# A change to a kernel

A Trainium2 kernel in raw Bass. Each change is traced through the code before it is run; then its result is given, and at the end why.

## The inputs

From the reference program:

~~~python
D_MODEL = 1024
BATCH = 1
SEQ = 128
DEPTH = 2
DEC_BATCH = 1
DEC_SEQ = 512
PAST_LEN = 128
GRID_W = 64
RMS_EPS = 1e-6
F32 = jnp.float32
DN_HEADS = 4
DN_DK = 128
DN_DV = 128
DN_W = DN_HEADS * DN_DK
DN_CONV = 5
DN_CHUNK = 64
DA_HEADS = 4
DA_DH = 64
DA_DV = 2 * DA_DH
DA_QK = DA_HEADS * 2 * DA_DH
DA_V = DA_HEADS * DA_DV
Q_BLOCK = 128
ROPE_BASE = 10000.0
HY_W = 512
HY_SHORT = 3
HY_BANDS = 8
HY_EMB = 1 + 2 * HY_BANDS
HY_ORDER = 64
HY_FAST_DECAY = 0.3
HY_SLOW_DECAY = 1.5
HY_TARGET = 1e-2
N_BRANCH = 3
D_FF = ((8 * D_MODEL // 3 + 255) // 256) * 256
COL_SIZES = (DN_W, DN_W, DN_W, 2 * DN_HEADS, 2 * DN_HEADS, DN_W,
             DA_QK, DA_QK, DA_V, 3 * HY_W, N_BRANCH * D_MODEL)
N_IN = sum(COL_SIZES)
kernel_name = 'hybrid_diffusion_deltanet_diffattn_hyena_step'
~~~

The reference program's inputs, by name, type and shape:

~~~text
x_prompt: float32 [1, 128, 1024]
x_sample: float32 [1, 512, 1024]
cache_k: float32 [1, 2, 4, 128, 128]
cache_v: float32 [1, 2, 4, 128, 128]
state_dn: float32 [1, 2, 2, 4, 128, 128]
c: float32 [1, 1024]
c_ctx: float32 [1024]
norm1_g: float32 [2, 1024]
norm2_g: float32 [2, 1024]
w_mod: float32 [2, 1024, 6144]
b_mod: float32 [2, 6144]
w_in: float32 [2, 1024, 8208]
dn_conv_w: float32 [2, 5, 1536]
dn_a_log: float32 [2, 2, 4]
dn_dt_bias: float32 [2, 2, 4]
dn_norm_g: float32 [2, 128]
da_lambda: float32 [2, 4, 64]
da_subln_g: float32 [2, 128]
hy_conv_w: float32 [2, 3, 1536]
hy_conv_b: float32 [2, 1536]
hy_w1: float32 [2, 17, 64]
hy_b1: float32 [2, 64]
hy_freq: float32 [2, 64]
hy_w2: float32 [2, 64, 64]
hy_b2: float32 [2, 64]
hy_w3: float32 [2, 64, 512]
hy_d: float32 [2, 512]
w_br_a: float32 [2, 512, 1024]
w_br_b: float32 [2, 512, 1024]
w_br_c: float32 [2, 512, 1024]
w_out: float32 [2, 1024, 1024]
w_ffn_in: float32 [2, 1024, 5632]
w_ffn_out: float32 [2, 2816, 1024]
final_g: float32 [1024]
~~~

## The kernel

This version passes the check below. Parts that the changes do not touch are left out, as marked.

~~~python
from contextlib import ExitStack
import math
import numpy as np
import concourse.bass as bass
from concourse import mybir
from concourse.alu_op_type import AluOpType as ALU
F32 = mybir.dt.float32
F32R = mybir.dt.float32r
ACT = mybir.ActivationFunctionType
AX_X = mybir.AxisListType.X
P = 128
D = 1024
KC = D // P
DEPTH = 2
NS, NP = 512, 128
NT = NS + NP
NCH = NT // P
H = 4
# ... lines 19 to 22 left out
PADW = 648
CW = NS + 2 + NP
NLEV = 7
# ... lines 26 to 28 left out
RAW = 4
HI = 2
UNIT = 1024
# ... lines 32 to 37 left out
PHASE_AT, UNITS, SPLITS = {}, 0, 0
# ... lines 39 to 44 left out
def offsets(parts):
    at, out = 0, {}
    for name, width in parts:
        out[name] = (at, at + width)
# ... lines 49 to 55 stand in the diff
CON, N_CON = offsets([
    ("ident", P), ("ones", P), ("tri", 2 * P), ("big", 2 * P), ("perm", P), ("levels", NLEV * 2 * P),
    ("final_g", KC), ("cond", KC * 2), ("b_first", 16)])
ROPE, N_ROPE = offsets([("cos", NS), ("sin", NS)])
HYC, N_HYC = offsets([("z", NT), ("deltas", 512), ("ndist", NCH)])
N_FWD = 4 * L_S + L_P
N_INV = 6 * NS + 2 * NP
class Turns:
# ... lines 64 to 77 left out
    def at(self, phase, name, layer, step=0):
        bank, base, k, per = self.where[phase, name]
        ahead = FIRST_FILLS if bank == "GP" else 0
        return bank, layer * self.total[bank] + step * per + (ahead + base + k + 1)
def tile_fills(prefix, tiles):
    return [f for t in range(tiles) for f in ((f"{prefix}{t}_a", ("G0", "GP")[t % 2]),
# ... lines 84 to 90 stand in the diff
        for g, _, _ in GROUPS:
            names += [f"D{lev}_{g}"] if lev < NLEV - 1 else []
            names += [f"E{lev}_{g}"]
# ... lines 94 to 99 stand in the diff
PLAN = [
# ... lines 101 to 106 stand in the diff
    ("attn", H, [("rot_q", "M0"), ("rot_k", "M1")]
     + [f for qb in range(4) for f in
        [(f"S{m}_{qb}{part}", SCORE_BANKS[(2 * qb + m) % 3][part == "b"]) for m in range(2) for part in "ab"]
        + [(f"T4_{qb}", "M4"), (f"T1_{qb}", "M4")]]
     + [("S_p0", "M0"), ("S_p1", "M2"), ("T_p", "M4"), ("o_s", "M1"), ("o_p", "M3"), ("oss_s", "M0"),
        ("oss_p", "M2"), ("mod", "GP")]),
# ... lines 113 to 126 left out
FIRST_FILLS = FIRST_MOD // RAW
# ... lines 128 to 131 left out
        self.sem, self.per = sem, per
    def at(self, step, k):
        return step * self.per + k
def trunk_program(nc, W, PARAMS, CONSTS, ROPES, HYCS, FWD, INV, X, Y, KNEW, VNEW, SNEW):
    ctx = ExitStack()
    with ctx:
# ... lines 138 to 140 left out
        place = {}
# ... lines 142 to 147 left out
        def rounded(name, room, col, cols):
            return nc.alloc_sbuf_tensor_at(name, [P, cols], F32R, offset=place[room] + 4 * col)
# ... lines 150 to 152 left out
        whi_ = sb("whi_room", HI * UNIT)
        big = sb("big", 16 * PADW + 12 * NT)
        outs = sb("outs", 12 * NT)
        par = sb("par", N_PAR)
        con = sb("con", N_CON)
# ... lines 158 to 162 left out
        sc = sb("sc", 4352)
# ... lines 164 to 179 left out
        PA = big[:, 0:16 * PADW].rearrange("p (i t) -> p i t", t=PADW)
# ... lines 181 to 185 left out
        def pr(name, rows=P):
            a, b = PAR[name]
            return par[0:rows, a:b]
        def cn(name, rows=P):
            a, b = CON[name]
            return con[0:rows, a:b]
        def cut(tensor, at, *shape):
            n = int(np.prod(shape))
            v = tensor[:, at:at + n]
            if len(shape) == 2:
                v = v.rearrange("p (a b) -> p a b", a=shape[0])
            if len(shape) == 3:
                v = v.rearrange("p (a b c) -> p a b c", a=shape[0], b=shape[1])
            return v
        ident, ones = cn("ident"), cn("ones")
        tri = cn("tri").rearrange("p (d n) -> p d n", d=2)
        bigm = cn("big").rearrange("p (d n) -> p d n", d=2)
# ... lines 203 to 209 stand in the diff
        ktok = cut(big, PB0 + 4864, NCH, P)
        vtok = cut(big, PB0 + 5504, NCH, P)
        oacc = cut(big, PB0 + 6144, NCH, P)
        t1 = cut(big, PB0 + 6784, 2, P)
        S = cut(big, PB0 + 7040, 2, P)
        DT = cut(big, PB0, 10, P)
        AT = cut(big, PB0 + 1280, 10, P)
        kd = cut(big, PB0 + 2560, 10, P)
        snew = cut(big, PB0 + 3840, 8, P)
        X_ = cut(outs, 4 * NT, 10, P)
# ... lines 220 to 226 stand in the diff
        gcum = cut(col, 80, *tok5)
        ngc = cut(col, 120, *tok5)
# ... lines 229 to 235 left out
        orn = cut(col, 408, NCH)
        epsc = cut(small, 0, 4)
# ... lines 238 to 243 left out
        gh = cut(small, 48, NCH, 2)
# ... lines 245 to 277 left out
        pair_g = ctx.enter_context(nc.psum_tensor("ps_G01", [P, 1024], F32))
        pair_h = ctx.enter_context(nc.psum_tensor("ps_GPM4", [P, 1024], F32))
        pair0 = ctx.enter_context(nc.psum_tensor("ps_M01", [P, 1024], F32))
        pair1 = ctx.enter_context(nc.psum_tensor("ps_M23", [P, 1024], F32))
# ... lines 282 to 333 left out
        conv_done = sig_("conv_done", 3)
        silu_done = sig_("silu_done", 3)
        rq_ready = sig_("rq_ready", 1)
        qk_ready = sig_("qk_normalised", 1)
        tok_ready = sig_("tok_ready", 1)
# ... lines 339 to 388 left out
        def turn(phase, name, layer, step=0):
            b, n = TURNS.at(phase, name, layer, step)
            return bank[b], filled[b], freed[b], n
        def unit_no(phase, k, layer, step):
            return layer * UNITS + step * len(PHASE_AT[phase][2]) + (FIRST_MOD + PHASE_AT[phase][0] + k)
# ... lines 394 to 399 stand in the diff
            sp.dma_start(con[:, :], CONSTS).then_inc(consts_in, 16)
            rv = ring[:, :].rearrange("p (s n) -> p s n", s=RAW)
# ... lines 402 to 414 left out
        def _(pe):
            def raw_unit(number_k, slot):
                pe.wait_ge(landed[slot], number_k)
# ... lines 418 to 440 left out
            def fill(phase, name, layer, step=0):
                ap, fl, fr, n = turn(phase, name, layer, step)
                pe.wait_ge(fr, n)
                return ap, fl
# ... lines 445 to 460 left out
            def sum_squares(phase, layer, src, k_count, wait):
# ... lines 462 to 476 left out
            with pe.Fori(0, DEPTH) as L:
# ... lines 478 to 491 left out
                ap, fl = fill("ba", "cum", L)
                gflat = col[:, 40:80]
# ... lines 494 to 499 stand in the diff
                        return fill("delta", name, L, hd)
# ... lines 501 to 533 stand in the diff
                        return cv[:, j, at:at + P]
                    for j, name in ((1, "KK_s"), (0, "QK_s")):
                        ap, fl = f(name)
# ... lines 537 to 549 left out
                    for lev in range(1, NLEV):
                        for g, first, n in G3:
                            pe.wait_ge(al_ready.sem, al_ready.at(Q, 3 * lev + g + 1))
                            if lev == 1:
                                pe.wait_ge(x0_ready.sem, x0_ready.at(Q, g + 1))
                            else:
                                pe.wait_ge(x_ready.sem, x_ready.at(Q, 3 * (lev - 2) + g + 1))
# ... lines 557 to 561 left out
                        for g, first, n in G3:
                            pe.wait_ge(p_ready.sem, p_ready.at(Q, 3 * (lev - 1) + g + 1))
                            if lev > 1:
                                pe.wait_ge(xt_ready.sem, xt_ready.at(Q, 3 * (lev - 1) + g + 1))
# ... lines 566 to 588 left out
                    for step in range(4):
# ... lines 590 to 603 left out
                        for d in range(2):
                            c = step if d == 0 else 3 - step
                            pe.wait_ge(vn_ready.sem, vn_ready.at(Q, 2 + 2 * step + d + 1))
                            ap, fl = f(f"o{step}_{'fb'[d]}")
                            m = pe.matmul(ap[:, 0:P], DT[:, 4 * d + c, :], vn[:, d, :], start=True, stop=True)
# ... lines 609 to 614 stand in the diff
                    for c in range(4):
                        m = pe.transpose(ap[:, c * P:(c + 1) * P], oacc[:, c, :], ident)
                    m.then_inc(fl, 1)
                    ap, fl = f("oT_p")
                    pe.transpose(ap[:, 0:P], oacc[:, 4, :], ident).then_inc(fl, 1)
# ... lines 620 to 623 left out
                for s in range(2):
                    parts("V", 2 * s, L, 0)
                    parts("V", 2 * s + 1, L, 0)
                    slot = (PHASE_AT["V"][0] + 2 * s) % RAW
# ... lines 628 to 641 left out
                with pe.Fori(0, H) as hd:
                    Q = L * H + hd
                    def f(name):
                        return fill("attn", name, L, hd)
# ... lines 646 to 652 left out
                    def transposed(qb):
# ... lines 654 to 659 left out
                        pe.transpose(ap[:, 0:P], aa[:, qb % 2, 4 * P:5 * P], ident).then_inc(fl, 1)
# ... lines 661 to 680 left out
                    pe.transpose(ap[:, P:2 * P], kall[:, NT:NT + P], ident).then_inc(fl, 1)
# ... lines 682 to 738 left out
                for j in range(4):
# ... lines 740 to 745 left out
                    pe.transpose(ap[:, 0:P], ov[:, 8 + j, NS:NT], ident).then_inc(fl, 1)
# ... lines 747 to 784 left out
                for g, (first, n) in enumerate(F_GROUPS):
# ... lines 786 to 788 left out
                    pe.wait_ge(act_ready, L * (FT // 2) + ((first + n) // 2))
# ... lines 790 to 794 left out
        def _(act):
            def drained(phase, name, layer, step=0, unit=None):
                ap, fl, fr, n = turn(phase, name, layer, step)
                if unit is None:
                    act.wait_ge(fl, n)
                else:
                    act.wait_ge(*unit_filled(phase, unit, layer, step))
                return ap, fr
            def read_tile(phase, name, t, layer, step, unit, dst_s, dst_p, func=ACT.Copy):
                _, fr_b = drained(phase, name + "_b", layer, step, unit)
                _, _, fr_a, _ = turn(phase, name + "_a", layer, step)
                nc.scalar.activation(dst_s, over_banks[t % 2][:, 0:NS], func).then_inc(fr_a, 1)
                nc.scalar.activation(dst_p, over_banks[t % 2][:, NS:NT], func).then_inc(fr_b, 1)
# ... lines 808 to 813 stand in the diff
                    nc.scalar.activation(hv[:, k, :], xv[:, k, :], ACT.Square).then_inc(sq_ready.sem, 1)
            def rms_root(phase, layer, k):
                ap, fr = drained(phase, "ss_s", layer)
                nc.scalar.activation(rstd[:, 0:NS], ap, ACT.Sqrt, bias=epsc[:, 0:1], scale=1.0 / D).then_inc(fr, 1)
                ap, fr = drained(phase, "ss_p", layer)
# ... lines 819 to 821 left out
            def round_tiles(layer, src, acts, sem_, value0=None):
                for k in range(len(src)):
                    nc.scalar.activation(acts[0][k], src[k], ACT.Copy).then_inc(sem_, 1)
            htiles = [hv[:, k, :] for k in range(KC)]
            def shift(layer, k0, mod_at):
                for k in range(KC):
                    act.wait_ge(hnorm.sem, hnorm.at(layer, k0 + k + 1))
                    nc.scalar.activation(hv[:, k, 0:NS], hv[:, k, 0:NS], ACT.Identity,
                                         bias=modv[:, mod_at + k, 0:1])
                    nc.scalar.activation(hv[:, k, NS:NT], hv[:, k, NS:NT], ACT.Identity,
                                         bias=modv[:, mod_at + k, 1:2])
                act.drain()
            with act.Fori(0, DEPTH) as L:
# ... lines 835 to 857 left out
                nc.scalar.activation(tmpd, tmpd, ACT.Ln, bias=1.0)
                act.drain().then_inc(sp_ready.sem, 1)
                act.wait_ge(cums.sem, cums.at(L, 1))
                nc.scalar.activation(egc, gcum, ACT.Exp)
# ... lines 862 to 867 stand in the diff
                        return drained("delta", name, L, hd)
                    for g, first, n in G3:
                        ap, fr = f(["R_f", "R_b", "R_p"][g])
                        for c in range(n):
                            d = g if g < 2 else c
                            ch = c if g < 2 else 4
                            m = nc.scalar.activation(DT[:, first + c, :], ap[:, c * P:(c + 1) * P], ACT.Exp,
# ... lines 875 to 901 stand in the diff
                    nc.scalar.activation(vtok[:, 0:4, :], ap.rearrange("p (a b) -> p a b", a=4), ACT.Copy).then_inc(fr, 1)
                    ap, fr = f("tok_p")
                    nc.scalar.activation(ktok[:, 4, :], ap[:, 0:P], ACT.Copy)
                    nc.scalar.activation(vtok[:, 4, :], ap[:, P:2 * P], ACT.Copy).then_inc(fr, 1)
                    act.drain().then_inc(tok_ready.sem, 1)
                    for g, first, n in G3:
                        ap, fr = f(f"X0_{GROUPS[g][0]}")
                        nc.scalar.activation(X_[:, first:first + n, :], ap[:, 0:n * P].rearrange("p (a b) -> p a b", a=n),
                                             ACT.Copy).then_inc(fr, 1)
                        act.drain().then_inc(x0_ready.sem, 1)
                    for lev in range(1, NLEV):
                        for g, first, n in G3:
                            ap, fr = f(f"P{lev}_{GROUPS[g][0]}")
                            nc.scalar.activation(PS[:, first:first + n, :],
# ... lines 916 to 921 stand in the diff
                                             scale=beta[:, 4, bass.ds(hd + 4 * d, 1)]).then_inc(fr, 1)
                        act.drain().then_inc(vn_ready.sem, 1)
                    for step in range(4):
                        for d in range(2):
                            c = step if d == 0 else 3 - step
                            ap, fr = f(f"vn{step}_{'fb'[d]}")
# ... lines 928 to 936 stand in the diff
                act.wait_ge(state_stored.sem, state_stored.at(L, 16))
                act.wait_ge(head_done.sem, head_done.at(L, 0) * H + H)
# ... lines 939 to 943 left out
                for s in range(2):
                    for c in range(3):
                        ap, fr = drained("V", f"c{c}_{s}", L, 0, 2 * s + 1 if c == 2 else None)
                        n = 2 if c < 2 else 1
                        nc.scalar.activation(VB[:, 2 * c:2 * c + n, 2 * s * P:2 * (s + 1) * P],
                                             ap[:, 0:n * 2 * P].rearrange("p (a b) -> p a b", a=n), ACT.Copy).then_inc(fr, 1)
# ... lines 950 to 952 left out
                with act.Fori(0, H) as hd:
                    Q = L * H + hd
                    def f(name):
                        return drained("attn", name, L, hd)
                    def turned(qb):
                        ap, fr = f(f"T4_{qb}")
                        nc.scalar.activation(aT[:, 0:4, qb * P:(qb + 1) * P], ap.rearrange("p (a b) -> p a b", a=4),
                                             ACT.Copy).then_inc(fr, 1)
                        ap, fr = f(f"T1_{qb}")
                        nc.scalar.activation(aT[:, 4, qb * P:(qb + 1) * P], ap[:, 0:P], ACT.Copy).then_inc(fr, 1)
                        act.drain().then_inc(at_copied.sem, 2)
                    for qb in range(5):
                        for m_ in range(2):
                            act.wait_ge(neg_max.sem, neg_max.at(Q, 2 * qb + m_ + 1))
                            if qb < 4:
# ... lines 968 to 970 left out
                                nc.scalar.activation(pp[:, qb % 2, m_, :], pair[:, 0:NT], ACT.Exp,
                                                     bias=mx[:, qb % 2, m_:m_ + 1], scale=0.125,
                                                     accum_out=rsum[:, qb % 2, m_:m_ + 1]).then_inc(freed[ba], 1)
                                act.drain().then_inc(freed[bb], 1)
                            else:
                                ap, fr = f(f"S_p{m_}")
                                nc.scalar.activation(pp[:, 0, m_, 0:P], ap[:, 0:P], ACT.Exp,
                                                     bias=mx[:, 0, m_:m_ + 1], scale=0.125,
                                                     accum_out=rsum[:, 0, m_:m_ + 1]).then_inc(fr, 1)
# ... lines 980 to 984 left out
                    nc.scalar.activation(knew[:, bass.ds(hd, 1), :].rearrange("p a t -> p (a t)"), ap[:, P:2 * P],
                                         ACT.Copy).then_inc(fr, 1)
                    act.drain().then_inc(at_copied.sem, 1)
                    ap, fr = f("o_s")
                    nc.scalar.activation(osb[:, 0:NS], ap, ACT.Copy).then_inc(fr, 1)
                    ap, fr = f("o_p")
                    nc.scalar.activation(osb[:, NS:NT], ap[:, 0:P], ACT.Copy).then_inc(fr, 1)
# ... lines 992 to 995 left out
                    nc.scalar.activation(osq[:, 0:NS], ap, ACT.Sqrt, bias=epsc[:, 0:1], scale=1.0 / P).then_inc(fr, 1)
# ... lines 997 to 1090 left out
        def _(dve):
            def drained(phase, name, layer, step=0, unit=None):
                ap, fl, fr, n = turn(phase, name, layer, step)
                if unit is None:
                    dve.wait_ge(fl, n)
                else:
                    dve.wait_ge(*unit_filled(phase, unit, layer, step))
                return ap, fr
# ... lines 1099 to 1114 left out
            tt, ts, stt = nc.vector.tensor_tensor, nc.vector.tensor_scalar, nc.vector.scalar_tensor_tensor
# ... lines 1116 to 1133 left out
            with dve.Fori(0, DEPTH) as L:
# ... lines 1135 to 1143 left out
                def scale(i, layer, value):
# ... lines 1145 to 1167 left out
                ts(gg, tmpc, 0.0, None, ALU.max).then_inc(fr, 1)
# ... lines 1169 to 1173 left out
                ap, fr = drained("ba", "cum", L)
# ... lines 1175 to 1179 left out
                ts(ngc, gcum, -1.0, None, ALU.mult)
                tt(ekd, egl, gcum, ALU.subtract)
                dve.drain().then_inc(cums.sem, 1)
# ... lines 1183 to 1208 stand in the diff
                    kp, frp = f("KQ_p")
                    def interaction(g, first, n):
                        dve.wait_ge(decay.sem, decay.at(Q, g + 1))
                        for c in range(n):
                            src = kk[:, c * P:(c + 1) * P] if g < 2 else kp[:, 0:P]
                            d = g if g < 2 else c
                            ch = c if g < 2 else 4
# ... lines 1216 to 1218 left out
                        for c in range(n) if g == 2 else range(1):
                            a, b = (first + c, first + c + 1) if g == 2 else (first, first + n)
                            src = (kp[:, P:2 * P].rearrange("p (a b) -> p a b", a=1) if g == 2
# ... lines 1222 to 1234 left out
                    for lev in range(1, NLEV):
                        for g, first, n in G3:
                            m3 = slice(first, first + n)
                            if lev < NLEV - 1:
# ... lines 1239 to 1241 left out
                                tt(X_[:, m3, :], X_[:, m3, :], ap[:, 0:n * P].rearrange("p (a b) -> p a b", a=n),
                                   ALU.subtract).then_inc(fr, 1)
                                dve.drain().then_inc(x_ready.sem, 1)
                            ap, fr = f(f"E{lev}_{GROUPS[g][0]}")
# ... lines 1246 to 1251 stand in the diff
                        nc.vector.tensor_copy(S[:, d, :], sv[:, bass.ds(hd + 4 * d, 1), :].rearrange("p a n -> p (a n)"))
                    dve.drain().then_inc(s_ready.sem, 1)
                    dve.wait_ge(tok_ready.sem, tok_ready.at(Q, 1))
                    ap, fr = f("o_p")
                    nc.vector.tensor_copy(oacc[:, 4, :], ap[:, 0:P])
# ... lines 1257 to 1260 left out
                    for step in range(4):
                        for d in range(2):
# ... lines 1263 to 1267 left out
                            if step < 2:
                                ts(t1[:, d, :], ap[:, P:2 * P], egc[:, c, cd], None, ALU.mult).then_inc(fr, 1)
# ... lines 1270 to 1273 left out
                        for d in range(2):
# ... lines 1275 to 1277 left out
                            if step < 3:
                                stt(S[:, d, :], S[:, d, :], egl[:, c, cd], ap[:, P:2 * P], ALU.mult, ALU.add)
                                dve.drain().then_inc(s_ready.sem, 1)
# ... lines 1281 to 1286 stand in the diff
                    nc.vector.reciprocal(orn, orn)
                    dve.drain()
                    for c in range(NCH):
                        ts(oacc[:, c, :], oacc[:, c, :], orn[:, c:c + 1], None, ALU.mult)
# ... lines 1291 to 1295 left out
                    stt(ot[:, 0:NS], ap, pr("dn_g"), zt[:, 2:514], ALU.mult, ALU.mult).then_inc(fr, 1)
                    ap, fr = f("oT_p")
                    stt(ot[:, NS:NT], ap[:, 0:P], pr("dn_g"), zt[:, 516:644], ALU.mult, ALU.mult).then_inc(fr, 1)
# ... lines 1299 to 1305 left out
                with dve.Fori(0, H) as hd:
                    Q = L * H + hd
                    def f(name):
                        return drained("attn", name, L, hd)
# ... lines 1310 to 1312 left out
                    for j, (name, dst) in enumerate((("rot_q", qall), ("rot_k", kall))):
                        src = PBq[:, bass.ds(hd + 4 * j, 1), 0:NS].rearrange("p a t -> p (a t)")
                        tt(dst[:, 0:NS], src, rope[:, ca:cb], ALU.mult)
                        ap, fr = f(name)
                        tt(rtmp, ap, rope[:, sa:sb_], ALU.mult).then_inc(fr, 1)
# ... lines 1318 to 1320 left out
                    def maxima(qb):
                        for m_ in range(2):
                            if qb < 4:
# ... lines 1324 to 1326 left out
                                src = (pair0, pair1, pair_g)[(2 * qb + m_) % 3][:, 0:NT]
                            else:
                                b, n = TURNS.at("attn", f"S_p{m_}", L, hd)
                                dve.wait_ge(filled[b], n)
                                src = bank[b][:, 0:P]
# ... lines 1332 to 1368 left out
                with dve.Fori(0, 3) as i:
                    for t in range(4):
                        dve.wait_ge(c_tile, L * 12 + i * 4 + (t + 1))
                        dve.sem_inc(passed, 1)
                        src = PA[:, bass.ds(i * 4 + t, 1), 0:PADW].rearrange("p a t -> p (a t)")
                        tap = [hw[:, bass.ds(i * 4 + t, 1), d] for d in range(3)]
# ... lines 1375 to 1471 left out
                def residual(phase, step, mod_at):
                    for t in range(4):
                        def add(ap, a, z, q):
# ... lines 1475 to 1510 left out
        def _(pool):
            def split(phase, units, layer, step=0):
                kinds = PHASE_AT[phase][2]
                for k in units:
                    q = kinds[:k].count("w")
                    base = FIRST_MOD + PHASE_AT[phase][0] + k
                    slot, to = base % RAW, (PHASE_AT[phase][1] + q) % HI
                    pool.wait_ge(landed[slot], 16 * (layer * (UNITS // RAW) + step * (len(kinds) // RAW) + (base // RAW + 1)))
# ... lines 1519 to 1531 left out
            with pool.Fori(0, DEPTH) as L:
# ... lines 1533 to 1536 left out
                with pool.Fori(0, H) as hd:
# ... lines 1538 to 1540 left out
                    def head_columns(src):
                        return src.rearrange("p c (d h) -> p c d h", d=2)[:, :, :, bass.ds(hd, 1)].rearrange(
                            "p c d a -> p c (d a)")
# ... lines 1544 to 1555 stand in the diff
                            if lev == 0:
                                pool.wait_ge(at_ready.sem, at_ready.at(Q, g + 1))
                            elif lev == 1:
                                pool.wait_ge(xt_ready.sem, xt_ready.at(Q, g + 1))
                            else:
                                pool.wait_ge(p_ready.sem, p_ready.at(Q, 3 * (lev - 2) + g + 1))
# ... lines 1562 to 1567 left out
                    pool.wait_ge(tok_ready.sem, tok_ready.at(Q, 1))
                    pool.sem_inc(passed, 1)
                    for g, first, n in G3:
                        for c in range(n):
                            d = g if g < 2 else c
                            ch = c if g < 2 else 4
# ... lines 1574 to 1578 left out
                pool.wait_ge(head_done.sem, head_done.at(L, 0) * H + H)
# ... lines 1580 to 1620 left out
    return np.concatenate([cos, sin], axis=1)
def constants(c, c_ctx, final_g, b_first):
    con = np.zeros((P, N_CON), np.float32)
    i = np.arange(P)
    def put(name, a):
        con[:, CON[name][0]:CON[name][1]] = a.reshape(P, -1)
# ... lines 1627 to 1635 left out
    lev = np.zeros((P, NLEV, 2, P), np.float32)
# ... lines 1637 to 1649 left out
    at = 0
# ... lines 1651 to 1683 left out
def kernel(x_prompt, x_sample, cache_k, cache_v, state_dn, c, c_ctx, norm1_g, norm2_g, w_mod, b_mod, w_in, dn_conv_w,
# ... lines 1685 to 1692 left out
    at = FIRST_MOD
    for l in range(DEPTH):
# ... lines 1695 to 1707 left out
        for g, (first, n) in enumerate(F_GROUPS):
# ... lines 1709 to 1713 left out
        for part in order:
            W[at:at + part.shape[0]] = part
            at += part.shape[0]
        def put(name, a, rows=P):
            a = np.asarray(a)
            par[l, 0:rows, PAR[name][0]:PAR[name][1]] = a.reshape(rows, -1)
        def column(v):
            v = np.asarray(v)
            return v.reshape(-1, P).T
        def everywhere(v):
            v = np.asarray(v).reshape(1, -1)
            return np.broadcast_to(v, (P, v.shape[1]))
        put("b_mod", column(b_mod[l]))
# ... lines 1727 to 1733 stand in the diff
        put("dt_bias", everywhere(dn_dt_bias[l]))
        put("dn_g", column(dn_norm_g[l]))
        put("sub_g", column(da_subln_g[l]))
        put("lam", everywhere(da_lambda[l]))
        put("w_ba", wi[:, 1536:1552].reshape(KC, P, 16).transpose(1, 0, 2))
# ... lines 1739 to 1770 left out
~~~

## The check

Each version is built for the chip and then run in the instruction-level simulator with its race detector on. The run must end, and the outputs must be finite and agree with the reference within bounds. A version can fail by a data race, a semaphore race, a deadlock, NaN or inf, wrong values, a read of memory that it has not written, or a refusal by the build. The simulator fills memory that was never written with NaN and refuses most reads of bytes that still belong to an earlier tile.

## Change 1, to the kernel above

~~~diff
--- before.py
+++ after.py
@@ -49,7 +49,7 @@
         at += width
     return out, at
 PAR, N_PAR = offsets([
-    ("b_mod", 48), ("b_next", 16), ("g1", KC), ("g2", KC), ("conv", 60), ("hconv", 36), ("hconv_b", 12), ("a_log", 8),
+    ("b_mod", 48), ("b_next", 16), ("g1", KC), ("g2", KC), ("conv", 65), ("hconv", 36), ("hconv_b", 12), ("a_log", 8),
     ("dt_bias", 8), ("dn_g", 1), ("sub_g", 1), ("lam", 256), ("w_ba", KC * 16), ("hy_w1", 64), ("hy_b1", 1),
     ("hy_fr", 1), ("hy_b2", 1), ("hy_w2", 64), ("hy_w3", 512), ("hy_d", 4), ("state", 8 * P), ("k_ctx", H * P),
     ("v_ctx", H * P), ("lam_init", 1), ("one_minus_lam", 1)])
@@ -84,7 +84,7 @@
                                               (f"{prefix}{t}_b", ("G1", "M4")[t % 2]))]
 GROUPS = [("f", 0, 4), ("b", 4, 4), ("p", 8, 2)]
 def delta_fills():
-    names = ["R_f", "R_b", "R_p", "ssq_q", "ssq_k", "ssq_p", "tok_k", "tok_v", "tok_p", "KK_s", "QK_s", "KQ_p"]
+    names = ["R_f", "R_b", "R_p", "tok_k", "tok_v", "tok_p", "KK_s", "QK_s", "KQ_p"]
     names += [f"X0_{g}" for g, _, _ in GROUPS]
     for lev in range(1, NLEV):
         names += [f"P{lev}_{g}" for g, _, _ in GROUPS]
@@ -94,6 +94,7 @@
     names += ["vn_pf", "vn_pb", "o_p"]
     for step in range(4):
         names += [f"kq{step}_f", f"kq{step}_b", f"vn{step}_f", f"vn{step}_b", f"o{step}_f", f"o{step}_b"]
+        names += [["ssq_q"], ["ssq_k"], ["ssq_p"], []][step]
     names += ["oT_s", "oT_p"]
     return [(n, f"M{i % 5}") for i, n in enumerate(names)]
 SCORE_BANKS = [("M0", "M1"), ("M2", "M3"), ("G0", "G1")]
@@ -101,6 +102,7 @@
     ("norm1", 1, [("ss_s", "M2"), ("ss_p", "M3")]),
     ("A", 4, tile_fills("t", 4)),
     ("ba", 1, [("ba", "M4"), ("cum", "M0")]),
+    ("first", 1, [("ssq_q", "M1"), ("ssq_k", "M2"), ("ssq_p", "M3")]),
     ("delta", H, delta_fills() + [("mod", "GP")]),
     ("B", 2, tile_fills("t", 4)),
     ("V", 1, [(f"c{c}_{s}", ("G0", "G1", "GP")[c]) for s in range(2) for c in range(3)]),
@@ -203,7 +205,12 @@
         levels = cn("levels").rearrange("p (l d n) -> p l d n", l=NLEV, d=2)
         def repeated(ap, n):
             return ap.unsqueeze(1).to_broadcast([P, n, ap.shape[-1]])
-        cv = cut(sc, 0, 3, CW)
+        cv = cut(sc, 0, 2, CW)
+        ahead = cut(whi_, 0, 3, CW)
+        osq_d = cut(sc, 1288, P)
+        gh_hi = nc.alloc_sbuf_tensor_at("gh_hi", [P, 16], F32R, offset=place["sc"] + 4 * 1424)
+        gh_lo = cut(sc, 1440, NCH, 2)
+        ghh = gh_hi[:, 0:10].rearrange("p (c d) -> p c d", d=2)
         sq = cut(sc, 1926, 2, NT)
         rr = cut(sc, 3206, 2, P)
         vn = cut(sc, 3462, 4, P)
@@ -220,7 +227,11 @@
         XT = cut(outs, 4 * NT + 1280, 10, P)
         AL = cut(outs, 4 * NT + 2560, 10, P)
         PS = cut(outs, 4 * NT + 3840, 10, P)
-        GU = PS
+        gu_hi = rounded("gu_hi", "outs", 4 * NT + 2560, 10 * P)
+        gu_lo = rounded("gu_lo", "outs", 4 * NT + 3840, 10 * P)
+        ident_r = rounded("ident_r", "con", CON["ident"][0], P)
+        ones_r = rounded("ones_r", "con", CON["ones"][0], P)
+        big_r = rounded("big_r", "con", CON["big"][0], 2 * P)
         tok5 = (NCH, 8)
         beta = cut(col, 0, *tok5)
         gg = cut(col, 40, *tok5)
@@ -394,6 +405,8 @@
         def unit_filled(phase, k, layer, step):
             return unit_used, unit_no(phase, k, layer, step) + 1
         G3 = [(0, 0, 4), (1, 4, 4), (2, 8, 2)]
+        def staging(layer, n):
+            return layer * (H + 1) + n
         @block.sync
         def _(sp):
             sp.dma_start(xv, X).then_inc(consts_in, 16)
@@ -494,6 +507,18 @@
                 pe.matmul(ap[:, 0:40], tri[:, 0, :], gflat, start=True, stop=True)
                 pe.matmul(ap[:, 40:80], tri[:, 1, :], gflat, start=True, stop=True)
                 pe.matmul(ap[:, 80:120], ones, gflat, start=True, stop=True).then_inc(fl, 1)
+                def norms_squared(j, filler, n):
+                    if j == 0:
+                        pe.wait_ge(silu_done.sem, silu_done.at(staging(L, n), 2))
+                    ap, fl = filler(("ssq_q", "ssq_k", "ssq_p")[j])
+                    if j < 2:
+                        m = pe.matmul(ap, ones, sq[:, j, 0:NS], start=True, stop=True)
+                    else:
+                        for i in range(2):
+                            m = pe.matmul(ap[:, i * P:(i + 1) * P], ones, sq[:, i, NS:NT], start=True, stop=True)
+                    m.then_inc(fl, 1)
+                for j in range(3):
+                    norms_squared(j, lambda name: fill("first", name, L), 0)
                 with pe.Fori(0, H) as hd:
                     Q = L * H + hd
                     def f(name):
@@ -501,33 +526,25 @@
                     pe.wait_ge(gu_ready.sem, gu_ready.at(Q, 1))
                     for g, first, n in G3:
                         ap, fl = f(["R_f", "R_b", "R_p"][g])
-                        bm = bigm if g == 2 else repeated(bigm[:, g, :], 4)
-                        pe.matmul(ap[:, 0:n * P].rearrange("p (a b) -> p a b", a=n), ident, bm, start=True, stop=False,
-                                  skip_group_check=True)
-                        for c in range(n):
-                            m = pe.matmul(ap[:, c * P:(c + 1) * P], ones, GU[:, first + c, :], start=False,
-                                          stop=(c == n - 1), skip_group_check=True)
-                        m.then_inc(fl, 1)
+                        out = ap[:, 0:n * P].rearrange("p (a b) -> p a b", a=n)
+                        br = big_r[:, :].rearrange("p (d n) -> p d n", d=2)
+                        pe.matmul(out, ident_r[:, :], br if g == 2 else repeated(br[:, g, :], 4), start=True, stop=False)
+                        pe.matmul(ap[:, 0:n * P], ones_r[:, :], gu_hi[:, first * P:(first + n) * P], start=False, stop=False)
+                        pe.matmul(ap[:, 0:n * P], ones_r[:, :], gu_lo[:, first * P:(first + n) * P], start=False, stop=True
+                                  ).then_inc(fl, 1)
                     mod_units("delta", (0, 1, 2), L, hd)
-                    pe.wait_ge(silu_done.sem, silu_done.at(Q, 2))
-                    for j, name in enumerate(("ssq_q", "ssq_k")):
-                        ap, fl = f(name)
-                        pe.matmul(ap, ones, sq[:, j, 0:NS], start=True, stop=True).then_inc(fl, 1)
-                    ap, fl = f("ssq_p")
-                    for j in range(2):
-                        m = pe.matmul(ap[:, j * P:(j + 1) * P], ones, sq[:, j, NS:NT], start=True, stop=True)
-                    m.then_inc(fl, 1)
                     mod_units("delta", (3,), L, hd)
                     pe.wait_ge(qk_ready.sem, qk_ready.at(Q, 1))
-                    pe.wait_ge(silu_done.sem, silu_done.at(Q, 3))
-                    for j, name in ((1, "tok_k"), (2, "tok_v")):
+                    pe.wait_ge(silu_done.sem, silu_done.at(staging(L, hd), 3))
+                    kv = (cv[:, 1, :], ahead[:, 2, :])
+                    for src, name in zip(kv, ("tok_k", "tok_v")):
                         ap, fl = f(name)
                         for c in range(4):
-                            m = pe.transpose(ap[:, c * P:(c + 1) * P], cv[:, j, c * P:(c + 1) * P], ident)
+                            m = pe.transpose(ap[:, c * P:(c + 1) * P], src[:, c * P:(c + 1) * P], ident)
                         m.then_inc(fl, 1)
                     ap, fl = f("tok_p")
-                    for j in (1, 2):
-                        m = pe.transpose(ap[:, (j - 1) * P:j * P], cv[:, j, NS + 2:NS + 2 + P], ident)
+                    for i, src in enumerate(kv):
+                        m = pe.transpose(ap[:, i * P:(i + 1) * P], src[:, NS + 2:NS + 2 + P], ident)
                     m.then_inc(fl, 1)
                     def qk(j, c):
                         at = c * P if c < 4 else NS + 2
@@ -609,6 +626,8 @@
                             if step < 3:
                                 m = pe.matmul(ap[:, P:2 * P], kd[:, 4 * d + c, :], vn[:, d, :], start=True, stop=True)
                             m.then_inc(fl, 1)
+                        if step < 3:
+                            norms_squared(step, f, hd + 1)
                         mod_units("delta", (4 + step,), L, hd)
                     pe.wait_ge(oscaled.sem, oscaled.at(Q, 1))
                     ap, fl = f("oT_s")
@@ -808,6 +827,10 @@
             def tiles(view, at, a, b):
                 return view[:, bass.ds(at, 1), a:b].rearrange("p a t -> p (a t)")
             act.wait_ge(consts_in, 32)
+            nc.scalar.activation(ident_r[:, :], ident, ACT.Copy)
+            nc.scalar.activation(ones_r[:, :], ones, ACT.Copy)
+            nc.scalar.activation(big_r[:, :], cn("big"), ACT.Copy)
+            act.drain()
             nc.scalar.activation(cond[:, :], cn("cond"), ACT.Silu).then_inc(cond_ready, 1)
             def squares(layer, base):
                 for k in range(KC):
@@ -862,6 +885,27 @@
                 nc.scalar.activation(egl, egl, ACT.Exp)
                 nc.scalar.activation(ekd, ekd, ACT.Exp)
                 act.drain().then_inc(cumx.sem, 1)
+                def silu(j, n):
+                    act.wait_ge(conv_done.sem, conv_done.at(staging(L, n), j + 1))
+                    nc.scalar.activation(ahead[:, j, :], ahead[:, j, :], ACT.Silu)
+                    act.drain()
+                    if j < 2:
+                        nc.scalar.activation(sq[:, j, 0:NS], ahead[:, j, 0:NS], ACT.Square)
+                        nc.scalar.activation(sq[:, j, NS:NT], ahead[:, j, NS + 2:CW], ACT.Square)
+                    act.drain().then_inc(silu_done.sem, 1)
+                def norms(j, reader):
+                    ap, fr = reader(("ssq_q", "ssq_k", "ssq_p")[j])
+                    if j < 2:
+                        nc.scalar.activation(sq[:, j, 0:NS], ap, ACT.Sqrt, bias=epsc[:, 1 - j:2 - j],
+                                             scale=float(P) if j == 0 else 1.0).then_inc(fr, 1)
+                    else:
+                        nc.scalar.activation(sq[:, 0, NS:NT], ap[:, 0:P], ACT.Sqrt, bias=epsc[:, 1:2], scale=float(P))
+                        nc.scalar.activation(sq[:, 1, NS:NT], ap[:, P:2 * P], ACT.Sqrt, bias=epsc[:, 0:1]).then_inc(fr, 1)
+                        act.drain().then_inc(rq_ready.sem, 1)
+                for j in range(3):
+                    silu(j, 0)
+                for j in range(3):
+                    norms(j, lambda name: drained("first", name, L))
                 with act.Fori(0, H) as hd:
                     Q = L * H + hd
                     def f(name):
@@ -875,27 +919,9 @@
                                                      bias=ngc[:, ch, bass.ds(hd + 4 * d, 1)])
                         m.then_inc(fr, 1)
                         act.drain().then_inc(decay.sem, 1)
-                    for j in range(3):
-                        act.wait_ge(conv_done.sem, conv_done.at(Q, j + 1))
-                        nc.scalar.activation(cv[:, j, :], cv[:, j, :], ACT.Silu)
-                        act.drain()
-                        if j < 2:
-                            nc.scalar.activation(sq[:, j, 0:NS], cv[:, j, 0:NS], ACT.Square)
-                            nc.scalar.activation(sq[:, j, NS:NT], cv[:, j, NS + 2:CW], ACT.Square)
-                            act.drain().then_inc(silu_done.sem, 1)
-                        else:
-                            act.drain().then_inc(silu_done.sem, 1)
                     zt = PA[:, bass.ds(hd + 12, 1), 0:PADW].rearrange("p a t -> p (a t)")
                     nc.scalar.activation(zt, zt, ACT.Silu)
                     act.drain().then_inc(siluz.sem, 1)
-                    for j, name in enumerate(("ssq_q", "ssq_k")):
-                        ap, fr = f(name)
-                        nc.scalar.activation(sq[:, j, 0:NS], ap, ACT.Sqrt, bias=epsc[:, 1 - j:2 - j],
-                                             scale=float(P) if j == 0 else 1.0).then_inc(fr, 1)
-                    ap, fr = f("ssq_p")
-                    nc.scalar.activation(sq[:, 0, NS:NT], ap[:, 0:P], ACT.Sqrt, bias=epsc[:, 1:2], scale=float(P))
-                    nc.scalar.activation(sq[:, 1, NS:NT], ap[:, P:2 * P], ACT.Sqrt, bias=epsc[:, 0:1]).then_inc(fr, 1)
-                    act.drain().then_inc(rq_ready.sem, 1)
                     ap, fr = f("tok_k")
                     nc.scalar.activation(ktok[:, 0:4, :], ap.rearrange("p (a b) -> p a b", a=4), ACT.Copy).then_inc(fr, 1)
                     ap, fr = f("tok_v")
@@ -916,6 +942,8 @@
                                                  ap[:, 0:n * P].rearrange("p (a b) -> p a b", a=n), ACT.Copy
                                                  ).then_inc(fr, 1)
                             act.drain().then_inc(p_ready.sem, 1)
+                        if lev in (3, 5):
+                            silu((lev - 3) // 2, hd + 1)
                     for d in range(2):
                         ap, fr = f(["vn_pf", "vn_pb"][d])
                         nc.scalar.activation(vn[:, 2 + d, :], ap[:, 0:P], ACT.Copy,
@@ -928,9 +956,14 @@
                             nc.scalar.activation(vn[:, d, :], ap[:, 0:P], ACT.Copy,
                                                  scale=beta[:, c, bass.ds(hd + 4 * d, 1)]).then_inc(fr, 1)
                             act.drain().then_inc(vn_ready.sem, 1)
+                        if step < 3:
+                            norms(step, f)
+                        if step == 0:
+                            silu(2, hd + 1)
                     act.wait_ge(osum.sem, osum.at(Q, 1))
                     for c in range(NCH):
-                        nc.scalar.activation(sq[:, 0, c * P:(c + 1) * P], oacc[:, c, :], ACT.Square, accum_out=orn[:, c:c + 1])
+                        nc.scalar.activation(osq_d, oacc[:, c, :], ACT.Square, accum_out=orn[:, c:c + 1])
+                        act.drain()
                     act.drain()
                     nc.scalar.activation(orn, orn, ACT.Sqrt, bias=epsc[:, 0:1], scale=1.0 / P)
                     act.drain().then_inc(orms.sem, 1)
@@ -1183,26 +1216,31 @@
                 dve.wait_ge(cumx.sem, cumx.at(L, 1))
                 ts(negc, egc, -1.0, None, ALU.mult)
                 dve.drain()
+                cw = pr("conv").rearrange("p (i d) -> p i d", d=5)
+                def convolve(j, d, n):
+                    src = PA[:, bass.ds(n + 4 * j, 1), 0:PADW].rearrange("p a t -> p (a t)")
+                    tap = cw[:, bass.ds(n + 4 * j, 1), d]
+                    if d == 0:
+                        ts(ahead[:, j, :], src[:, 0:CW], tap, None, ALU.mult)
+                    else:
+                        stt(ahead[:, j, :], src[:, d:d + CW], tap, ahead[:, j, :], ALU.mult, ALU.add)
+                    if d == 4:
+                        dve.drain().then_inc(conv_done.sem, 1)
+                    else:
+                        dve.drain()
+                for j in range(3):
+                    for d in range(5):
+                        convolve(j, d, 0)
+                dve.wait_ge(rq_ready.sem, rq_ready.at(staging(L, 0), 1))
+                nc.vector.reciprocal(sq, sq)
+                dve.drain()
                 with dve.Fori(0, H) as hd:
                     Q = L * H + hd
                     def f(name):
                         return drained("delta", name, L, hd)
-                    cw = pr("conv").rearrange("p (i d) -> p i d", d=5)
-                    for j in range(3):
-                        src = PA[:, bass.ds(hd + 4 * j, 1), 0:PADW].rearrange("p a t -> p (a t)")
-                        def w(d):
-                            return cw[:, bass.ds(hd + 4 * j, 1), d]
-                        ts(cv[:, j, :], src[:, 0:CW], w(0), None, ALU.mult)
-                        dve.drain()
-                        for d in range(1, 5):
-                            stt(cv[:, j, :], src[:, d:d + CW], w(d), cv[:, j, :], ALU.mult, ALU.add)
-                            dve.drain().then_inc(conv_done.sem, 1) if d == 4 else dve.drain()
-                    dve.wait_ge(rq_ready.sem, rq_ready.at(Q, 1))
-                    nc.vector.reciprocal(sq, sq)
-                    dve.drain()
                     for j in range(2):
-                        tt(cv[:, j, 0:NS], cv[:, j, 0:NS], sq[:, j, 0:NS], ALU.mult)
-                        tt(cv[:, j, NS + 2:CW], cv[:, j, NS + 2:CW], sq[:, j, NS:NT], ALU.mult)
+                        tt(cv[:, j, 0:NS], ahead[:, j, 0:NS], sq[:, j, 0:NS], ALU.mult)
+                        tt(cv[:, j, NS + 2:CW], ahead[:, j, NS + 2:CW], sq[:, j, NS:NT], ALU.mult)
                     dve.drain().then_inc(qk_ready.sem, 1)
                     kk, frk = f("KK_s")
                     qq, frq = f("QK_s")
@@ -1246,6 +1284,11 @@
                             tt(XT[:, m3, :], XT[:, m3, :], ap[:, 0:n * P].rearrange("p (a b) -> p a b", a=n),
                                ALU.subtract).then_inc(fr, 1)
                             dve.drain().then_inc(xt_ready.sem, 1)
+                            slot = 3 * (lev - 1) + g
+                            if slot == 0:
+                                dve.wait_ge(tok_ready.sem, tok_ready.at(Q, 1))
+                            if slot < 15:
+                                convolve(slot // 5, slot % 5, hd + 1)
                     dve.drain().then_inc(inverse_done, 1)
                     sv = pr("state").rearrange("p (i n) -> p i n", i=8)
                     for d in range(2):
@@ -1281,6 +1324,8 @@
                             tt(oacc[:, c, :], t1[:, d, :], ap[:, 0:P], ALU.add).then_inc(fr, 1)
                         dve.drain()
                     dve.drain().then_inc(osum.sem, 1)
+                    dve.wait_ge(rq_ready.sem, rq_ready.at(staging(L, hd + 1), 1))
+                    nc.vector.reciprocal(sq, sq)
                     drained("delta", "mod", L, hd, 7)
                     add_bias(8, hd * 8 + 16, pr("b_mod")[:, bass.ds(hd * 8 + 16, 8)])
                     dve.wait_ge(orms.sem, orms.at(Q, 1))
@@ -1544,12 +1589,17 @@
                     nc.gpsimd.tensor_copy(gh, head_columns(gg))
                     nc.gpsimd.tensor_copy(eh, head_columns(ekd))
                     pool.drain()
-                    for g, first, n in G3:
-                        for c in range(n):
-                            d = g if g < 2 else c
-                            ch = c if g < 2 else 4
-                            nc.gpsimd.tensor_scalar(GU[:, first + c, :], tri[:, d, :], gh[:, ch, d:d + 1],
-                                                    None, ALU.mult)
+                    nc.gpsimd.tensor_copy(ghh, gh)
+                    pool.drain()
+                    nc.gpsimd.tensor_tensor(gh_lo, gh, ghh.bitcast(F32), ALU.subtract)
+                    pool.drain()
+                    for part, gu in ((ghh.bitcast(F32), gu_hi), (gh_lo, gu_lo)):
+                        for g, first, n in G3:
+                            for c in range(n):
+                                d = g if g < 2 else c
+                                ch = c if g < 2 else 4
+                                nc.gpsimd.tensor_scalar(gu[:, (first + c) * P:(first + c + 1) * P], tri[:, d, :],
+                                                        part[:, ch, d:d + 1], None, ALU.mult)
                     pool.drain().then_inc(gu_ready.sem, 1)
                     def level(lev):
                         for g, first, n in G3:
@@ -1727,7 +1777,7 @@
         put("b_next", column(b_mod[(l + 1) % DEPTH])[:, 0:16])
         put("g1", column(norm1_g[l]))
         put("g2", column(norm2_g[l]))
-        put("conv", np.asarray(dn_conv_w[l]).reshape(5, 12, P).transpose(2, 1, 0))
+        put("conv", np.pad(np.asarray(dn_conv_w[l]).reshape(5, 12, P).transpose(2, 1, 0), ((0, 0), (0, 1), (0, 0))))
         put("hconv", np.asarray(hy_conv_w[l]).reshape(3, 12, P).transpose(2, 1, 0))
         put("hconv_b", column(hy_conv_b[l]))
         put("a_log", everywhere(dn_a_log[l]))
~~~

### Trace

1. Hunks in order.
- PAR: `conv` grows from 60 to 65 columns.
- `delta_fills`: `ssq_q/k/p` leave the front and follow steps 0, 1, 2; banks `M{i % 5}` shift.
- PLAN: new phase `first` on M1, M2, M3.
- SBUF: `cv` becomes 2×CW; new `ahead` (in `whi_`), `osq_d`, `gh_hi` (F32R), `gh_lo`, `ghh`.
- `GU` becomes `gu_hi`, `gu_lo` (F32R, over AL and PS); `ident_r`, `ones_r`, `big_r` are F32R tensors over `con`.
- `staging(layer, n)` = layer·5 + n.
- PE: `norms_squared`; three F32R matmuls per R bank; transposes read `cv[:, 1]` and `ahead[:, 2]`; `norms_squared(step, f, hd + 1)`.
- ACT: in-place rounding of three constants; `silu`, `norms` before and inside the head loop; Square output moves to `osq_d`.
- DVE: `convolve` before the loop and between levels; reciprocal for the next head.
- Pool: hi/lo split of `gh`.
- Host: `conv` padded to 13 rows.

2. Layout. CW = 512 + 2 + 128 = 642. In `sc`: `cv` 0..1284, `osq_d` 1288..1416, `gh_hi` 1424..1440, `gh_lo` 1440..1450, `sq` from 1926; all disjoint. `ahead` needs 1926 of HI·UNIT = 2048 columns. `gu_hi` at 4·NT + 2560 lies on AL, `gu_lo` at 4·NT + 3840 on PS, 1280 columns each. Growth is 5 columns of `par`.

3. Indices. `n + 4 * j` at hd = 3 gives n = 4: PA tiles 4, 8, 12 of 16 and `cw` rows 4, 8, 12 of 13; row 12 is the zero pad. `src[:, d:d + CW]` ends at 646 ≤ 648. Tile 12 is head 0's z tile, whose Silu ACT finished at hd = 0, ahead of that head's `tok_ready`. The extra pass gives finite values, so Sqrt with eps and the reciprocal stay finite.

4. Semaphore counts. `conv_done`: 3 before the loop, 3 per head (slots 4, 9, 14): 15 per layer. Head hd's conv j raises it to 15L + 3(hd+1) + j + 1, which equals `at(staging(L, hd+1), j+1)`. `silu_done` follows the same pattern; `rq_ready` rises 5 per layer, once per `norms(2)`. For L = 1, hd = 3: waits at 3·9 + 3 = 30 and 9 + 1 = 10, both the final counts.

5. Bank turns. PE fills `ssq_*` after `o{step}_b`, as in the name list; ACT drains it after `vn{step}`. PE's `kq{step+1}` does not precede it. Phase `first` follows `cum` on PE, and ACT drains it after `silu(2, 0)`. The fill order matches the plan.

6. Deadlock? `silu(0)` after P3 waits for slot 4 (lev 2, g 1), which needs E2, hence P2 copies, already issued. `silu(1)` after P5 waits for slot 9 (lev 4, g 0). `silu(2)` after step 0 waits for slot 14 (lev 5, g 2). PE's `ssq_q` after step 0 waits for silu count 2, raised after lev 5. DVE waits for `rq_ready` after `osum`; ACT raises it at step 2, before its `osum` wait. No cycle appears.

7. Overwrite of `ahead`. `ahead[:, 0:2]` is read by DVE's `tt`, followed by `dve.drain()`. `ahead[:, 2]` is read by PE's tok_v and tok_p transposes; DVE waits on `tok_ready.at(Q, 1)` at slot 0, raised after ACT drained tok_p, which PE fills on completion. `silu(2, hd+1)` rewrites it after slot 14. PE reads it next head under `silu_done.at(staging(L, hd), 3)`. These orders hold.

8. `sq`. ACT writes `sq[:, 0]` after lev 3; the last reader was DVE's `tt` before `qk_ready`, which PE awaited before tok_k, which ACT drained. PE reads `sq` after silu count 2; ACT's Sqrt into `sq[:, 0, 0:NS]` waits for the `ssq_q` fill. `norms(2)` writes the prompt columns after their matmuls. The in-loop `reciprocal(sq, sq)` has no drain directly after, but `reciprocal(orn, orn)` and `dve.drain()` follow before the next head's `tt`. After head 3 that same drain precedes the end of the head.

9. `osq_d`: five Squares into one buffer, each followed by `act.drain()`, which orders them.

10. `ahead` in `whi_`. This room holds the F32R split weights. Its last use before delta is phase A, whose banks were drained before `ba` and `cums`. Pool's next splits follow `pool.wait_ge(head_done...)`. Whether `mod_units("delta", ...)` splits into `whi_` is in lines left out; `raw_unit` and `b_mod` on GP suggest nothing firm, so no finding is drawn.

11. `gu_hi` over AL. Pool writes it at the head's start; PE's earlier readers of AL are the level matmuls of the previous head. The old `GU = PS` was guarded by Pool's head-start waits (lines 1538 to 1540, left out); PS is read by PE in the E matmuls, later than AL in each level, so a guard covering the last PS read covers AL. Within a head, Pool's `level(0)` waits on `at_ready`, which DVE raises after `decay`, which follows the R matmuls that read `gu_hi`. The AL write is thus ordered.

12. In-place rounding of constants. ACT writes `ident_r`, `ones_r`, `big_r` over the bytes of `ident`, `ones`, `big` after `consts_in` 32, then drains and raises `cond_ready`. Does another engine read those bytes unordered? PE's first `ones` use is `sum_squares`, gated by ACT's later squares; `ident` comes later still. DVE reads of `ident` sit in delta, behind ACT-dependent waits. `tri` is untouched. 1.0 and 0.0 round exactly. The printed PE reads of `ident` and `ones` as F32 still use the `con` name, over bytes last written under another tensor name; the Trainium skill does not say how such aliases are treated, and the written bytes are valid.

13. Legality of new operands. Pool writes F32R through `tensor_copy(ghh, gh)` and `tensor_scalar` into SBUF only, never PSUM. Matmul outputs are 512 or 256 columns within one bank, first with `start=True`, which per the Trainium skill's page "PSUM — Partial Sum Buffer" clears the bank's bits; the first matmul writes all n·P columns, so the next two accumulate. `skip_group_check` is dropped while the first output is 3-D and the rest 2-D over the same columns; the group is one region with one start and one stop. Both operands of each matmul are F32R, and each was written as F32R by a compute engine. Pool's dependent steps are separated by `pool.drain()`.

14. Values. hi + lo restores `gh` up to rounding of lo; `tri` is a 0/1 factor, so `gu_hi` is exact. R keeps near-fp32 accuracy.

15. Weighing. No certain fault shows in the printed lines. Remaining risks are a build check on F32R aliases or the group check, and unseen use of `whi_` during delta. The riskiest new access is DVE's overwrite of `ahead[:, 2]` against PE's transposes, closed by `dve.wait_ge(tok_ready.sem, tok_ready.at(Q, 1))` at slot 0. The forecast is a pass.

Verdict before the run: it passes the check (chance of passing: 57 in 100).

### Result

The version read memory that it had not written, or went out of bounds.

~~~text
RuntimeError: Attempt to read data for sbuf tensor con_56 (id: 14) accessed memory that's potentially conflicting with
  - ones_r_72 (line 151, 
~~~

## Trying a fix

Step 12 names the aliases and lets them stand. `con_56` is `con`, read by its own name as `ones`; `ones_r_72`, made at line 151, owns those bytes after ACT's rounding. The message is cut there. Likely first reader: `sum_squares`. `ident` and `bigm` need the same cure: F32 views of the rounded tensors.

~~~diff
--- before.py
+++ after.py
@@ -233,4 +233,6 @@
         ones_r = rounded("ones_r", "con", CON["ones"][0], P)
         big_r = rounded("big_r", "con", CON["big"][0], 2 * P)
+        ident, ones = ident_r[:, :].bitcast(F32), ones_r[:, :].bitcast(F32)
+        bigm = big_r[:, :].bitcast(F32).rearrange("p (d n) -> p d n", d=2)
         tok5 = (NCH, 8)
         beta = cut(col, 0, *tok5)
@@ -828,6 +830,6 @@
                 return view[:, bass.ds(at, 1), a:b].rearrange("p a t -> p (a t)")
             act.wait_ge(consts_in, 32)
-            nc.scalar.activation(ident_r[:, :], ident, ACT.Copy)
-            nc.scalar.activation(ones_r[:, :], ones, ACT.Copy)
+            nc.scalar.activation(ident_r[:, :], cn("ident"), ACT.Copy)
+            nc.scalar.activation(ones_r[:, :], cn("ones"), ACT.Copy)
             nc.scalar.activation(big_r[:, :], cn("big"), ACT.Copy)
             act.drain()
~~~

After the rounding, every printed use of `ident` and `ones` reads the tensor that wrote the bytes, while ACT's three source reads still name `con`. No space or semaphore count changes, and `ghh.bitcast(F32)` already got through the build. The risks are a left-out `cn("ident")` or `cn("ones")`, a read ahead of the rounding, and a later fault so far hidden, above all a use of `whi_` during delta. A pass is somewhat more likely than not. Chance of passing: 62 in 100.

The patched version passed the check.

The run confirms that renamed reads end the refusal; it was not run on a chip. The patch only quiets the check: addresses, values and order stay the same, and nothing is given up. "`ident` and `bigm` need the same cure" is not shown for `bigm`: no printed line reads it after the change, since PE takes `big_r`, a read in left-out lines cannot be ruled out, and its view was not tested alone. Naming `sum_squares` as first reader is a guess at a left-out body.

## Why change 1 failed

The rule is the simulator's: most reads of bytes that still belong to another tensor are refused. The check's text says this of an earlier tile; the message and the patched run show that the tensor under which the bytes were last written decides. Before the change, of the printed lines only the DMA into `con[:, :]` wrote these bytes, so writer and readers agreed. On a chip the bytes of `ident` and `ones` hold 1.0 and 0.0 after `act.drain()`, so likely only the checker objects to these reads (not run on a chip). The values of `big` are set in left-out lines, so step 12's "1.0 and 0.0 round exactly" does not settle its rounding.

The trace in hindsight. Step 12 reached the spot and let it go with "the written bytes are valid". Valid bytes do not suffice: the check's own text says that most reads of bytes that still belong to an earlier tile are refused, and `ident, ones = cn("ident"), cn("ones")` beside `nc.alloc_sbuf_tensor_at` in `rounded` shows two tensors on one address. Step 15 then ranked this only as "a build check on F32R aliases"; the build went through and the failure came at run time. Its "No certain fault shows in the printed lines" is false too, because the printed matmul on `cum` reads `ones` under `con` after `ones_r` was written. The patched version passed without touching the buffer orders of steps 7 and 8. Step 5's "PE's `kq{step+1}` does not precede it" is right, and the counts of steps 2 to 4 (642, 1926, 646, 30, 10) recount correctly.

To carry over. When a change allocates a new tensor with `alloc_sbuf_tensor_at` over bytes of an existing one and writes through it, list every later read of those bytes and check that each uses the tensor that wrote them last; most reads under the old name are refused by the simulator even when the values are unchanged.
